# A change to a kernel

A Trainium2 kernel in raw Bass. Each change is traced through the code before it is run; then its result is given, and at the end why.

## The inputs

From the reference program:

~~~python
D_MODEL = 2048
BATCH = 1
SEQ = 256
DEPTH = 1
DEC_BATCH = 8
DEC_SEQ = 1
PAST_LEN = 2048
PAGE_SIZE = 128
HEAD_DIM = 128
N_HEADS = D_MODEL // HEAD_DIM
N_HEADS_SB = N_HEADS // 4
N_HEADS_MEM = 4
N_HEADS_DIL = N_HEADS - N_HEADS_SB - N_HEADS_MEM
W_DIL = N_HEADS_DIL * HEAD_DIM
W_SB = N_HEADS_SB * HEAD_DIM
W_MEM = N_HEADS_MEM * HEAD_DIM
PROJ_W = 3 * W_DIL + 3 * W_SB + W_MEM
DIL_PATTERNS = ((128, 1), (512, 4), (2048, 16))
WIN_MAX = max(w for w, _ in DIL_PATTERNS)
N_MEM = 256
D_FF = ((8 * D_MODEL // 3 + 255) // 256) * 256
ROPE_THETA = 10000.0
RMS_EPS = 1e-6
HALF_STEP = 0.5
Q_BLOCK = 128
ATTN_SCALE = HEAD_DIM ** -0.5
SB_BIAS_INIT = -6.0
POOL_NUM, POOL_DEN = 5, 4
kernel_name = 'hymba_dilated_stickbreak_memory_decoder_step'
~~~

The reference program's inputs, by name, type and shape:

~~~text
x_prompt: float32 [1, 256, 2048]
x_sample: float32 [8, 1, 2048]
mem_prompt: float32 [1, 256, 2048]
cache_win_k: float32 [1, 8, 2048, 8, 128]
cache_win_v: float32 [1, 8, 2048, 8, 128]
cache_sb_k: float32 [1, 160, 128, 4, 128]
cache_sb_v: float32 [1, 160, 128, 4, 128]
cache_mem_k: float32 [1, 8, 256, 4, 128]
cache_mem_v: float32 [1, 8, 256, 4, 128]
page_table: int32 [8, 16]
g_ffn1_pre: float32 [1, 2048]
w_ffn1_gu: float32 [1, 2048, 11264]
w_ffn1_down: float32 [1, 5632, 2048]
g_ffn1_post: float32 [1, 2048]
g_mix_pre: float32 [1, 2048]
w_in: float32 [1, 2048, 5120]
sb_bias: float32 [1, 4]
g_mem: float32 [1, 2048]
w_mem_kv: float32 [1, 2048, 1024]
g_out_a: float32 [1, 1024]
g_out_b: float32 [1, 512]
g_out_m: float32 [1, 512]
w_out: float32 [1, 2048, 2048]
g_mix_post: float32 [1, 2048]
g_ffn2_pre: float32 [1, 2048]
w_ffn2_gu: float32 [1, 2048, 11264]
w_ffn2_down: float32 [1, 5632, 2048]
g_ffn2_post: float32 [1, 2048]
~~~

## The kernel

This version passes the check below. Parts that the changes do not touch are left out, as marked.

~~~python
from contextlib import ExitStack
import numpy as np
import concourse.bass as bass
from concourse import mybir
F32 = mybir.dt.float32
F32R = mybir.dt.float32r
I32 = mybir.dt.int32
ACT = mybir.ActivationFunctionType
ALU = mybir.AluOpType
AX = mybir.AxisListType
P = 128
D_MODEL = 2048
SEQ = 256
DEC = 8
TOK = SEQ + DEC
KT = D_MODEL // P
D_FF = 5632
FF_STEPS = D_FF // 512
PAST = 2048
PAGE = 128
PAGES = PAST // PAGE
HD = 128
H_WIN, H_SB, H_MEM = 8, 4, 4
HEADS = H_WIN + H_SB + H_MEM
W_WIN, W_SB, W_MEM = H_WIN * HD, H_SB * HD, H_MEM * HD
N_MEM = 256
SCALE = HD ** -0.5
EPS = 1e-6
FAR = -1e30
RAW_SLOTS = 4
UNIT_SLOTS = 4
AHEAD = 3
CH_MEM = 0
CH_FFN1 = CH_MEM + 8
CH_IN = CH_FFN1 + 12 * FF_STEPS
CH_OUT = CH_IN + 40
CH_FFN2 = CH_OUT + 16
CH_END = CH_FFN2 + 12 * FF_STEPS
G_MEM, G_PRE1, G_POST1, G_PREM, G_OUT, G_POSTM, G_PRE2, G_POST2 = range(0, 128, 16)
IN_GROUPS = [0, 1, 6, 9, 2, 3, 7, 4, 5, 8]
KB, VA = 8, 12
WIN_PARTS = [(1920, 1, 128), (0, 16, 96), (1536, 4, 96)]
TILES_B = PAGES // 2 + 3 + 1
K_SLOTS = 4
V_SLOTS = 7
V_TILES = DEC * TILES_B
SHARE = 8
def tile_rows(tile):
    k = tile % TILES_B
    return WIN_PARTS[k - PAGES // 2][2] if PAGES // 2 <= k < TILES_B - 1 else P
def sums_ended(tile):
    if tile < 0:
        return []
    b, k = divmod(tile, TILES_B)
    return [2 * b] if k == PAGES // 2 - 1 else [2 * b + 1] if k == TILES_B - 1 else []
def share(i, part=None):
    at = (0, SHARE) if part is None else ((0, 3), (3, 5), (5, SHARE))[part]
    return range(min(SHARE * i + at[0], V_TILES), min(SHARE * i + at[1], V_TILES))
def decoder_step(nc, x_prompt, x_sample, mem_prompt, win_k, win_v, sb_k, sb_v, mem_k, mem_v, page_table,
                 gains, w_gu, w_down, w_in, sb_bias, w_mem_kv, w_out, consts, outs):
    (y_prompt, y_sample, nwk_p, nwv_p, nsk_p, nsv_p, nmk_p, nmv_p, nwk_s, nwv_s, nsk_s, nsv_s) = outs
    with ExitStack() as ctx:
        def sb(name, shape, dt=F32, where=ctx):
            return where.enter_context(nc.sbuf_tensor(name, shape, dt))
        def sem(name):
            return ctx.enter_context(nc.semaphore(name))
        raw = sb("raw", [P, RAW_SLOTS, 4, 512])
        wh = sb("wh", [P, UNIT_SLOTS, 2, 512], F32R)
        wl = sb("wl", [P, UNIT_SLOTS, 2, 512], F32R)
        with ExitStack() as part:
            k_cache = sb("k_cache", [P, K_SLOTS, 1024], F32, part)
        with ExitStack() as part:
            sums = sb("sums", [P, 2, 512], F32, part)
        xT = sb("xT", [P, KT, TOK])
        memkT = sb("memkT", [P, H_MEM, N_MEM])
        memv = sb("memv", [P, 2, W_MEM])
        G = sb("G", [P, P])
        ident = sb("ident", [P, P])
        ones = sb("ones", [P, P])
        tri = sb("tri", [P, P])
        cosT = sb("cosT", [P, TOK])
        sinT = sb("sinT", [P, TOK])
        win_count = sb("win_count", [P, 2, SEQ])
        sb_mask = sb("sb_mask", [P, 2, SEQ])
        part_count = sb("part_count", [P, 3])
        pick = sb("pick", [P, 4, DEC * 4])
        eps = sb("eps", [P, 2])
        r_out = sb("r_out", [P, TOK])
        bias = sb("bias", [P, H_SB])
        pages = sb("pages", [1, DEC * PAGES], I32)
        root = sb("root", [P, TOK])
        r_pre = sb("r_pre", [P, TOK])
        r_post = sb("r_post", [P, TOK])
        sq = sb("sq", [P, 2, TOK])
        acc = sb("acc", [P, 3, TOK])
        with ExitStack() as part:
            xh = sb("xh", [P, KT, TOK], F32R, part)
            xl = sb("xl", [P, KT, TOK], F32R, part)
        with ExitStack() as part:
            v_cache = sb("v_cache", [P, V_SLOTS, 1024], F32, part)
            rows = sb("rows", [P, 2, 512], F32, part)
        with ExitStack() as part:
            out_rows = sb("out_rows", [P, 2, D_MODEL], F32, part)
            out_rows_s = sb("out_rows_s", [DEC, D_MODEL], F32, part)
        xh_space = sb("xh_space", [P, 2 * KT * TOK])
        with ExitStack() as part:
            x_rows = sb("x_rows", [P, 2, D_MODEL], F32, part)
        with ExitStack() as part:
            qT = sb("qT", [P, HEADS, TOK], F32, part)
        y = sb("y", [P, KT, TOK])
        with ExitStack() as part:
            hh = sb("hh", [P, 2, 4, TOK], F32R, part)
            hl = sb("hl", [P, 2, 4, TOK], F32R, part)
            gate = sb("gate", [P, 4, TOK], F32, part)
            hidden = sb("hidden", [P, 4, TOK], F32, part)
        with ExitStack() as part:
            mem_rows = sb("mem_rows", [P, 2, D_MODEL], F32, part)
            memvT = sb("memvT", [P, H_MEM, N_MEM], F32, part)
            mem_out = sb("mem_out", [P, 2, W_MEM], F32, part)
        with ExitStack() as part:
            sb("keys_half", [P, VA * TOK], F32, part)
            zt = sb("zt", [P, 512], F32, part)
            soft = sb("soft", [P, 512], F32, part)
            low = sb("low", [P, 512], F32, part)
            spent = sb("spent", [P, 512], F32, part)
            mask_far = sb("mask_far", [P, 2, SEQ], F32, part)
        kv = sb("kv", [P, 24, TOK])
        with ExitStack() as part:
            xs_rows = sb("xs_rows", [DEC, D_MODEL], F32, part)
            gain_rows = sb("gain_rows", [P, P], F32, part)
        with ExitStack() as part:
            swap = sb("swap", [P, 8, TOK], F32, part)
        v_rows = sb("v_rows", [P, 2, 12 * HD])
        with ExitStack() as part:
            q_s = sb("q_s", [DEC, D_MODEL], F32, part)
        with ExitStack() as part:
            q_rows = sb("q_rows", [P, D_MODEL], F32, part)
        with ExitStack() as part:
# ... lines 139 to 147 left out
        ps = [ctx.enter_context(nc.psum_tensor(f"ps{i}", [P, 512], F32)) for i in range(8)]
        q_scratch = nc.dram_tensor("q_scratch", (DEC, D_MODEL), F32, kind="Internal").ap()
        x_park = nc.dram_tensor("x_park", (P, KT * TOK), F32, kind="Internal").ap()
# ... lines 151 to 156 left out
        NORMS = ["mem", "ffn1", "post1", "mix", "out_a", "out_b", "out_m", "postm", "ffn2", "post2"]
        PREPS = ["mem", "ffn1", "mix", "out", "ffn2"]
# ... lines 159 to 165 left out
        g_done, u_done, d_done = ([sem(f"{n}_done{l}") for l in range(2)] for n in "gud")
        g_read, silu_done, gate_ready, u_read, hh_made, hl_made, y_added = (
            [sem(f"{n}{l}") for l in range(2)]
            for n in ("g_read", "silu_done", "gate_ready", "u_read", "hh_made", "hl_made", "y_added"))
        memp_done, memp_read = sem("memp_done"), sem("memp_read")
        mem_turned, mem_rows_made = sem("mem_turned"), sem("mem_rows_made")
        in_done, in_read = sem("in_done"), sem("in_read")
        out_done, out_read = sem("out_done"), sem("out_read")
        roped, dve_step, act_step, pool_step = sem("roped"), sem("dve_step"), sem("act_step"), sem("pool_step")
        q_turned, q_s_made, q_stored = sem("q_turned"), sem("q_s_made"), sem("q_stored")
# ... lines 176 to 180 left out
        UPDATES = ["mix", "ffn2", "end"]
# ... lines 182 to 200 left out
        def nth(name):
            return NORMS.index(name) + 1
        def unit_of(chunk):
            return 2 * chunk
        def is_sb(h):
            return H_WIN <= h < H_WIN + H_SB
        def per_head(ap, n):
            return ap.rearrange("p (b h) -> p b h", h=n)
        def halves(ap):
            return ap.rearrange("p (b a h) -> p a b h", a=2, h=4)
        def heads_first(ap):
            return ap.rearrange("p h b -> p b h")
        def over_heads(t, n):
            return t[:].rearrange("p (a t) -> p a t", a=1).to_broadcast([P, n, TOK])
        def take_rows(eng, r):
            t, q = r % 3, r // 3
            dst = out_rows[:, t] if t < 2 else out_rows_s
            dst, src = dst[:, 512 * q:512 * q + 512], ps[r % 8][0:P if t < 2 else DEC, :]
            eng.wait_ge(y_turned, r + 1)
            if r % 2 == 0:
                eng.activation(dst, src, ACT.Copy).then_inc(y_rows_made[0], 1)
            else:
                eng.tensor_copy(dst, src).then_inc(y_rows_made[1], 1)
        block = ctx.enter_context(nc.Block())
        @block.sync
        def _(sp):
            def load_const(tile, src):
                sp.dma_start(tile, src).then_inc(const_loaded, 16)
            def load_chunk(n, slot, src, first=False):
                if not first:
                    sp.wait_ge(lo_made, 2 * n - 6)
                sp.dma_start(raw[:, slot], src).then_inc(w_loaded[slot], 16)
            for tile, src in ((gain_rows, gains), (ident, consts["ident"]), (ones, consts["ones"])):
                sp.dma_start(tile[:], src).then_inc(first_loaded, 16)
            for t in range(2):
                sp.dma_start(mem_rows[:, t], mem_prompt[0, P * t:P * t + P]).then_inc(mem_loaded, 16)
            wmem = w_mem_kv[0].rearrange("(k p) n -> p k n", p=P)
            for n in range(4):
                load_chunk(n, n, wmem[:, 4 * n:4 * n + 4, 0:512], first=True)
            for t in range(2):
                sp.dma_start(x_rows[:, t], x_prompt[0, P * t:P * t + P]).then_inc(rows_loaded, 16)
            sp.dma_start(xs_rows[:], x_sample[:, 0]).then_inc(rows_loaded, 16)
            load_const(tri[:], consts["tri"])
            load_const(cosT[:], consts["cos"])
            load_const(sinT[:], consts["sin"])
            load_const(win_count[:], consts["win_count"])
# ... lines 247 to 253 left out
            def ffn(l, base):
                wgu = w_gu[l][0].rearrange("(k p) n -> p k n", p=P)
                wdn = w_down[l][0].rearrange("(k p) n -> p k n", p=P)
                def gate_up(i, n):
                    for half in range(2):
                        for c in range(4):
                            load_chunk(n + 4 * half + c, c,
                                       wgu[:, 4 * c:4 * c + 4, bass.ds(i * 512 + half * D_FF, 512)])
                def down(i, n):
                    for q in range(4):
                        load_chunk(n + q, q, wdn[:, bass.ds(i * 4, 4), 512 * q:512 * q + 512])
                gate_up(0, base)
                for pair in range(0, (FF_STEPS - 1) // 2):
                    i = pair * 2 + 1
                    for a in range(2):
                        gate_up(i + a, i * 12 + (base - 4 + 12 * a))
                        down(i + (a - 1), i * 12 + (base + 4 + 12 * a))
                down(FF_STEPS - 1, base + 12 * FF_STEPS - 4)
            ffn(0, CH_FFN1)
            win_ = w_in[0].rearrange("(k p) n -> p k n", p=P)
            wout = w_out[0].rearrange("(k p) n -> p k n", p=P)
            def load_in(n):
                g, c = divmod(n, 4)
                if n < 40:
                    src, col = win_, IN_GROUPS[g]
                else:
                    src, col = wout, g - 10
                load_chunk(CH_IN + n, c, src[:, 4 * c:4 * c + 4, 512 * col:512 * col + 512])
            def load_tile(b, k, dst, done, pool, window, memory):
                if k < PAGES // 2:
                    for j in range(2):
                        page = sp.value_load(pages[0:1, bass.ds(b * PAGES + (2 * k + j), 1)])
                        sp.dma_start(dst[:, 512 * j:512 * j + 512],
                                     pool[0][bass.ds(page, 1)].rearrange("a p h d -> p (a h d)")
                                     ).then_inc(done, 16)
                elif k < TILES_B - 1:
                    at, step, n = WIN_PARTS[k - PAGES // 2]
                    src = window[0][bass.ds(b, 1)][:, at:at + step * (n - 1) + 1:step]
                    sp.dma_start(dst[0:n], src.rearrange("a p h d -> p (a h d)")).then_inc(done, 32)
                else:
                    src = memory[0][bass.ds(b, 1)].rearrange("a (t p) h d -> p (a t) (h d)", p=P)
                    sp.dma_start(dst.rearrange("p (t n) -> p t n", t=2), src).then_inc(done, 32)
            def load_queries(b, head, n, s):
                sp.dma_start(q_rows[:, HD * head:HD * (head + n)],
                             q_scratch[b:b + 1, HD * head:HD * (head + n)].to_broadcast([P, HD * n])
                             ).then_inc(s, 16)
            for n in range(12):
                load_in(n)
            sp.wait_ge(squared["mix"], KT)
            sp.wait_ge(xl_ready["mix"], KT)
            sp.dma_start(x_park, xT[:].rearrange("p k t -> p (k t)")).then_inc(x_parked, 16)
            sp.wait_ge(const_loaded, 16 * 9)
            for n in range(12, 16):
                load_in(n)
            sp.wait_ge(x_parked, 16)
            for k in range(K_SLOTS):
                load_tile(0, k, k_cache[:, k], k_loaded[k], sb_k, win_k, mem_k)
            for n in range(16, 16 + 6):
                load_in(n)
            sp.wait_ge(q_stored, 16)
            n = 16 + 6
            for b in range(DEC):
                for k in range(TILES_B):
                    if k == 0:
                        sp.wait_ge(k_used, b * TILES_B + PAGES // 2)
                        load_queries(b, H_WIN, H_SB, q_loaded[0])
                    if k == PAGES // 2:
                        sp.wait_ge(k_used, b * TILES_B + TILES_B)
                        load_queries(b, H_WIN + H_SB, H_MEM, q_loaded[1])
                        load_queries(b, 0, H_WIN, q_loaded[1])
                    if b > 0 or k >= K_SLOTS:
                        sp.wait_ge(k_used, (b + 1) * TILES_B + k - K_SLOTS + 1)
                        load_tile(b, k, k_cache[:, k % K_SLOTS], k_loaded[k % K_SLOTS], sb_k, win_k, mem_k)
                    if k % 4 == 3 and n < 42:
                        load_in(n)
                        n += 1
            sp.wait_ge(unit_used, unit_of(CH_IN + 40))
            load_in(42)
            load_in(43)
            for tile in range(V_TILES):
                if tile >= V_SLOTS:
                    sp.wait_ge(v_weighed, tile - V_SLOTS + 1)
                load_tile(tile // TILES_B, tile % TILES_B, v_cache[:, tile % V_SLOTS], v_loaded[tile % V_SLOTS],
                          sb_v, win_v, mem_v)
            sp.wait_ge(v_weighed, V_TILES)
            sp.wait_ge(sum_picked, 2 * DEC)
            sp.dma_start(xT[:].rearrange("p k t -> p (k t)"), x_park).then_inc(x_back, 16)
            for n in range(44, 56):
                load_in(n)
            ffn(1, CH_FFN2)
            for r in range(12):
                t, q = r % 3, r // 3
                sp.wait_ge(y_rows_made[r % 2], r // 2 + 1)
                if t < 2:
                    dst, src = y_prompt[0, P * t:P * t + P, 512 * q:512 * q + 512], out_rows[:, t]
                else:
                    dst, src = y_sample[:, 0, 512 * q:512 * q + 512], out_rows_s
                sp.dma_start(dst, src[:, 512 * q:512 * q + 512]).then_inc(y_stored, 16)
            sp.wait_ge(y_stored, 16 * 12)
        @block.tensor
        def _(pe):
            def unit(v, slot, rh, rl, k0, bank, width, first, last, done=None, guard=None):
                pe.wait_ge(lo_made, v + 1)
                for j in range(4):
                    if first and guard is not None:
                        guard(j)
                    out = ps[bank + j][:, 0:width]
                    for kk in range(2):
                        w_hi = wh[:, slot, kk, P * j:P * j + P]
                        w_lo = wl[:, slot, kk, P * j:P * j + P]
                        pe.matmul(out, w_hi, rh(k0 + kk), start=first and kk == 0, stop=False)
                        pe.matmul(out, w_hi, rl(k0 + kk), start=False, stop=False)
                        mm = pe.matmul(out, w_lo, rh(k0 + kk), start=False, stop=last and kk == 1)
                    if last and j < 3:
                        mm.then_inc(done, 1)
                mm.then_inc(unit_used, 1)
            def group(v, width, bank, done, guard, ready=None):
                for c in range(8):
                    if ready is not None:
                        pe.wait_ge(ready, 2 * c + 2)
                    unit(v + c, c % UNIT_SLOTS, lambda k: xh[:, k, 0:width], lambda k: xl[:, k, 0:width],
                         2 * c, bank, width, c == 0, c == 7, done, guard)
            def sum_partitions(name, bank, a=0, width=TOK):
                pe.wait_ge(squared[name], {"out_a": H_WIN, "out_b": H_SB, "out_m": H_MEM}.get(name, KT))
                pe.matmul(ps[bank][:, 0:width], ones[:], acc[:, a, 0:width], start=True, stop=True
                          ).then_inc(summed, 1)
            pe.wait_ge(first_loaded, 16 * 3)
            pe.transpose(ps[7][:, 0:P], gain_rows[:], ident[:]).then_inc(gains_turned, 1)
            pe.wait_ge(mem_loaded, 32)
            for k in range(KT):
                if k >= 4:
                    pe.wait_ge(turn_read, k - 3)
                for t in range(2):
                    mm = pe.transpose(ps[k % 4][:, P * t:P * t + P], mem_rows[:, t, P * k:P * k + P], ident[:])
                mm.then_inc(turned, 1)
            pe.wait_ge(gains_ready, 1)
            group(0, N_MEM, 4, memp_done, None, xl_ready["mem"])
            pe.wait_ge(turn_read, KT)
            sum_partitions("mem", 0, width=N_MEM)
            pe.wait_ge(rooted, nth("mem"))
            group(8, N_MEM, 0, memp_done, None)
            pe.wait_ge(rows_loaded, 48)
            pe.wait_ge(memp_read, 4)
            for k in range(KT):
                if k >= 4:
                    pe.wait_ge(turn_read, KT + k - 3)
                out = ps[4 + k % 4]
                for t in range(2):
                    pe.transpose(out[:, P * t:P * t + P], x_rows[:, t, P * k:P * k + P], ident[:])
                pe.transpose(out[:, SEQ:TOK], xs_rows[:, P * k:P * k + P], ident[0:DEC, 0:DEC]
                             ).then_inc(turned, 1)
            pe.wait_ge(memp_read, 8)
            for i, src in enumerate((memkT, memvT)):
                for t in range(2):
                    for h in range(H_MEM):
                        mm = pe.transpose(ps[2 * i + t][:, P * h:P * h + P], src[:, h, P * t:P * t + P], ident[:])
                    mm.then_inc(mem_turned, 1)
            def ffn(l, base, name, guard_g, guard_u, bank_free):
                u0 = unit_of(base)
                def gate_up(s, v):
                    def g_guard(j):
                        pe.wait_ge(g_read[l], (s - 1) * 4 + (j + 1))
                        pe.wait_ge(y_added[l], s * 16 + (j + 1 - 8))
                    def u_guard(j):
                        pe.wait_ge(u_read[l], (s - 1) * 4 + (j + 1))
                        pe.wait_ge(y_added[l], s * 16 + (j + 1 - 4))
                    group(v, TOK, 0, g_done[l], g_guard)
                    group(v + 8, TOK, 4, u_done[l], u_guard)
                def down(i, par, v, end=False):
                    def guard(q, j):
                        if q >= 2:
                            pe.wait_ge(y_added[l], i * 16 + (16 + 4 * (q - 2) + j + 1))
                        elif end:
                            pe.wait_ge(y_added[l], i * 16 + (8 + 4 * q + j + 1))
                        else:
                            pe.wait_ge((g_read[l], u_read[l])[q], i * 4 + (4 + j + 1))
                    pe.wait_ge(hl_made[l], i * 4 + 4)
                    for q in range(4):
                        for c in range(2):
                            unit(v + (2 * q + c), (2 * q + c) % UNIT_SLOTS,
                                 lambda k: hh[:, par, k], lambda k: hl[:, par, k],
                                 2 * c, 4 * (q % 2), TOK, c == 0, c == 1, d_done[l], lambda j: guard(q, j))
                group(u0, TOK, 0, g_done[l], guard_g, xl_ready[name])
                bank_free()
                sum_partitions(name, 7)
                pe.wait_ge(rooted, nth(name))
                group(u0 + 8, TOK, 4, u_done[l], guard_u)
                for pair in range(0, (FF_STEPS - 1) // 2):
                    i = pair * 2 + 1
                    for a in range(2):
                        v = i * 24 + (u0 - 8 + 24 * a)
                        gate_up(i + a, v)
                        down(i + (a - 1), a % 2, v + 16)
                down(FF_STEPS - 1, (FF_STEPS - 1) % 2, u0 - 8 + 24 * FF_STEPS, end=True)
                pe.wait_ge(y_added[l], 16 + 16 * FF_STEPS)
                sum_partitions(("post1", "post2")[l], 0)
            def wait_one(j, s, n):
                if j == 0:
                    pe.wait_ge(s, n)
            ffn(0, CH_FFN1, "ffn1", lambda j: wait_one(j, mem_rows_made, 4), lambda j: None,
                lambda: pe.wait_ge(turn_read, 2 * KT))
            u_in = unit_of(CH_IN)
            def in_group(g, par, guard=None):
                def before_last(j):
                    pe.wait_ge(in_read, (g - 2) * 4 + (j + 1))
                group(g * 8 + u_in, TOK, 4 * par, in_done, before_last if guard is None else guard,
                      xl_ready["mix"] if isinstance(g, int) and g == 0 else None)
            pe.wait_ge(rooted, nth("post1"))
            in_group(0, 0, lambda j: None)
            sum_partitions("mix", 7)
            in_group(1, 1, lambda j: wait_one(j, rooted, nth("mix")))
            for g in range(2, 5):
                in_group(g, g % 2)
            pe.wait_ge(roped, 1)
            pe.wait_ge(in_read, 16)
            for b in range(4):
                for h in range(4):
                    mm = pe.transpose(ps[4 + b][0:DEC, HD * h:HD * h + HD], qT[:, 4 * b + h, SEQ:TOK], ident[:])
                mm.then_inc(q_turned, 1)
            in_group(5, 1, lambda j: pe.wait_ge(q_s_made, j + 1))
            for pair in range(0, 2):
                for a in range(2):
                    in_group(pair * 2 + (6 + a), a)
            pe.wait_ge(roped, 2)
            pe.wait_ge(in_read, 40)
            pe.wait_ge(kv_scaled, 24)
            for r in range(18):
                if r >= 4:
                    pe.wait_ge(kv_rows_made, r - 3)
                out, grp, t = ps[r % 4], r // 3, r % 3
                for h in range(4):
                    src = kv[:, 4 * grp + h]
                    if t < 2:
                        mm = pe.transpose(out[:, HD * h:HD * h + HD], src[:, P * t:P * t + P], ident[:])
                    else:
                        mm = pe.transpose(out[0:DEC, HD * h:HD * h + HD], src[:, SEQ:TOK], ident[:])
                mm.then_inc(kv_turned, 1)
            pe.wait_ge(new_prod, 2)
            pe.matmul(ps[6][:, 0:64], ones[:], small[:, 0, 0:64], start=True, stop=True).then_inc(new_score, 1)
            pe.wait_ge(s_spent, 1)
            pe.matmul(ps[5][:], tri[:], spent[:], start=True, stop=False, skip_group_check=True)
            pe.wait_ge(pages_summed, 5)
            page = DEC * H_SB
            pe.matmul(ps[5][:, 0:512 - page], ones[:], soft[:, page:512], start=False, stop=True,
                      skip_group_check=True).then_inc(s_rem, 1)
            pe.wait_ge(p_ready, 3)
            for c in range(3):
                pe.matmul(ps[4][:, 0:64], ones[:], zw[:, 2 * c:2 * c + 2].rearrange("p a b h -> p b a h"), start=c == 0, stop=c == 2)
            for c in range(2):
                mm = pe.matmul(ps[4][:, 64:96], ones[:], zm[:, c], start=c == 0, stop=c == 1)
            mm.then_inc(den_done, 1)
            def score(i):
                h, bank = i, i % 2
                if i >= 2:
                    pe.wait_ge(s_free if i - 2 < H_WIN + H_SB else e_made, i - 1)
                if H_WIN <= h < H_WIN + H_SB:
                    for t in range(2):
                        mm = pe.matmul(ps[bank][:, SEQ * t:SEQ * t + SEQ],
                                       kv[:, KB + h - H_WIN, P * t:P * t + P], qT[:, h, 0:SEQ],
                                       start=True, stop=True)
                else:
                    keys = kv[:, h, 0:SEQ] if h < H_WIN else memkT[:, h - H_WIN - H_SB]
                    for t in range(2):
                        mm = pe.matmul(ps[bank][:, SEQ * t:SEQ * t + SEQ], qT[:, h, P * t:P * t + P], keys,
                                       start=True, stop=True)
                mm.then_inc(scored, 1)
            def turn(i):
                h, bank = i, 2 + i % 2
                if i >= 2:
                    pe.wait_ge(pt_made, i - 1)
                pe.wait_ge(b_done, i + 1)
                if H_WIN <= h < H_WIN + H_SB:
                    out = ps[bank]
                    pe.matmul(out[:, 0:SEQ], tri[:], spent[:, 0:SEQ], start=True, stop=False)
                    pe.matmul(out[:, 0:SEQ], ones[:], spent[:, SEQ:512], start=False, stop=True)
                    mm = pe.matmul(out[:, SEQ:512], tri[:], spent[:, SEQ:512], start=True, stop=True)
                else:
                    for kt in range(2):
                        for qt in range(2):
                            mm = pe.transpose(ps[bank][:, SEQ * kt + P * qt:SEQ * kt + P * qt + P],
                                              sm[:, i % 2, qt, P * kt:P * kt + P], ident[:])
                mm.then_inc(c_made, 1)
            def weigh(i):
                h = i
                if i >= 1:
                    pe.wait_ge(o_read, i)
                pe.wait_ge(pt_made, i + 1)
                for kt in range(2):
                    if h < H_WIN + H_SB:
                        val = v_rows[:, kt, HD * h:HD * h + HD]
                    else:
                        at = HD * (h - H_WIN - H_SB)
                        val = memv[:, kt, at:at + HD]
                    mm = pe.matmul(ps[4][:, 0:SEQ], val, pT[:, i % 2, kt], start=kt == 0, stop=kt == 1)
                mm.then_inc(o_done, 1)
            pe.wait_ge(kv_rows_made, 18)
            score(0)
            score(1)
            pe.wait_ge(banks_open, 1)
            def weigh_values(tile):
                b, k = divmod(tile, TILES_B)
                n = tile_rows(tile)
                pe.wait_ge(v_loaded[tile % V_SLOTS], 32 * (tile // V_SLOTS + 1))
                if k == 0 and b >= 1:
                    pe.wait_ge(sum_taken, 2 * b - 1)
                if k == PAGES // 2 and b >= 1:
                    pe.wait_ge(sum_taken, 2 * b)
                for j in range(2):
                    values = v_cache[0:n, tile % V_SLOTS, 512 * j:512 * j + 512]
                    if k < PAGES // 2:
                        bank, q, first, last = 5, (2 * k + j) % 4, k < 2, k >= PAGES // 2 - 2
                        by = zsb[:, 2 * k + j].rearrange("p b h -> p (b h)")
                    elif k < TILES_B - 1:
                        c = k - PAGES // 2
                        bank, q, first, last = 6, j, c == 0, c == 2
                        by = zw[0:n, 2 * c + j].rearrange("p b h -> p (b h)")
                    else:
                        bank, q, first, last = 6, 2 + j, True, True
                        by = zm[:, j].rearrange("p b h -> p (b h)")
                    mm = pe.matmul(ps[bank][32 * q:32 * q + 32, :], by, values, start=first, stop=last)
                mm.then_inc(v_weighed, 1)
            def pick_sums(tile):
                for number in sums_ended(tile):
                    pe.wait_ge(sum_taken, number + 1)
                    b = number // 2
                    heads = range(H_WIN, H_WIN + H_SB) if number % 2 == 0 else [*range(H_WIN), *range(H_WIN + H_SB, HEADS)]
                    for h in heads:
                        kind = 0 if number % 2 == 0 else 1 + h // 4 if h < H_WIN else 3
                        at = HD * (h % 4)
                        mm = pe.matmul(ps[7][:, DEC * h + b:DEC * h + b + 1], sums[:, number % 2, at:at + HD],
                                       pick[:, kind, 4 * b + h % 4:4 * b + h % 4 + 1], start=True, stop=True)
                    mm.then_inc(sum_picked, 1)
            pe.wait_ge(p_ready, 3)
            pe.wait_ge(s_weight, 1)
            for i in range(HEADS):
                for part in range(2):
                    for tile in share(i, part):
                        weigh_values(tile)
                        pick_sums(tile - 2)
                if i >= 1:
                    weigh(i - 1)
                if i + 2 < HEADS:
                    score(i + 2)
                for tile in share(i, 2):
                    weigh_values(tile)
                    pick_sums(tile - 2)
                    if tile == V_TILES - 1:
                        pick_sums(tile - 1)
                        pick_sums(tile)
                turn(i)
            weigh(HEADS - 1)
            pe.wait_ge(sample_sq, 3)
            for i, name in enumerate(("out_a", "out_b", "out_m")):
                sum_partitions(name, i, a=i)
            u_out = unit_of(CH_OUT)
            for g in range(4):
                def guard(j):
                    if g == 0:
                        pe.wait_ge(o_read, HEADS)
                    elif g == 1:
                        wait_one(j, rooted, nth("out_m"))
                    else:
                        pe.wait_ge(out_read, 4 * (g - 2) + j + 1)
                group(u_out + 8 * g, TOK, 4 * ((g + 1) % 2), out_done, guard, xl_ready["out"] if g == 0 else None)
            pe.wait_ge(out_read, 16)
            sum_partitions("postm", 0)
            ffn(1, CH_FFN2, "ffn2", lambda j: wait_one(j, rooted, nth("postm")), lambda j: None, lambda: None)
            pe.wait_ge(rooted, nth("post2"))
            for r in range(12):
                t, q = r % 3, r // 3
                if t == 0:
                    pe.wait_ge(x_ready["end"], 4 * q + 4)
                if r >= 8:
                    pe.wait_ge(y_rows_made[r % 2], (r - 8) // 2 + 1)
                for k in range(4):
                    src = xT[:, 4 * q + k]
                    if t < 2:
                        mm = pe.transpose(ps[r % 8][:, P * k:P * k + P], src[:, P * t:P * t + P], ident[:])
                    else:
                        mm = pe.transpose(ps[r % 8][0:DEC, P * k:P * k + P], src[:, SEQ:TOK], ident[:])
                mm.then_inc(y_turned, 1)
        @block.scalar
        def _(act):
            def split(c, i=0, per=24):
                if isinstance(i, int):
                    c, i = i * per + c, 0
                    if c >= unit_of(CH_END):
                        return
                raw_slot = (c // 2) % RAW_SLOTS
                if c % 2 == 0:
                    act.wait_ge(w_loaded[raw_slot], i * (per // 8 * 16) + 16 * (c // 8 + 1))
                if c >= UNIT_SLOTS or not isinstance(i, int):
                    act.wait_ge(unit_used, i * per + (c - UNIT_SLOTS + 1))
                act.activation(wh[:, c % UNIT_SLOTS], raw[:, raw_slot, 2 * (c % 2):2 * (c % 2) + 2], ACT.Copy
                               ).then_inc(hi_made, 1)
            def upper(name, k, ready, n, gain):
                act.wait_ge(ready, n)
                src = qT if name == "out" else xT
                width = N_MEM if name == "mem" else TOK
                scale = 1.0 if gain is None else G[:, gain + k:gain + k + 1]
                act.activation(xh[:, k, 0:width], src[:, k, 0:width], ACT.Copy, scale=scale
                               ).then_inc(xh_ready[name], 1)
            def take_root(name, bank, size, before, half=False, width=TOK):
                act.wait_ge(summed, nth(name))
                if before is not None:
                    act.wait_ge(r_ready, nth(before))
                f = 4.0 if half else 1.0
                act.activation(root[:, 0:width], ps[bank][:, 0:width], ACT.Sqrt, scale=f / size,
                               bias=eps[:, 1:2] if half else eps[:, 0:1]).then_inc(rooted, 1)
            def square(name, k, src, ready=None, n=0):
                if ready is not None:
                    act.wait_ge(ready, n)
                if k >= 2:
                    act.wait_ge(squared[name], k - 1)
                act.activation(sq[:, k % 2], src[:, k], ACT.Square).then_inc(sq_made[name], 1)
            def squares_behind(name, c):
                if c >= 1:
                    for k in (2 * c - 2, 2 * c - 1):
                        square(name, k, xT)
            act.wait_ge(eps_ready, 2)
            act.wait_ge(gains_ready, 1)
            for c in range(AHEAD):
                split(c)
            for c in range(8):
                for k in (2 * c, 2 * c + 1):
                    upper("mem", k, turn_read, k + 1, G_MEM)
                split(c + AHEAD)
            take_root("mem", 0, D_MODEL, None, width=N_MEM)
            for c in range(8, 16):
                split(c + AHEAD)
            for i in range(4):
                act.wait_ge(mem_turned, i + 1)
                dst = mem_out[:, i] if i < 2 else memv[:, i - 2]
                act.activation(dst, ps[i][:], ACT.Copy).then_inc(mem_rows_made, 1)
            def ffn(l, base, name, ready, ready_n, gain, before):
                u0 = unit_of(base)
                def silu(s):
                    for j in range(4):
                        act.wait_ge(g_read[l], s * 4 + (j + 1))
                        act.activation(gate[:, j], gate[:, j], ACT.Silu).then_inc(silu_done[l], 1)
                def upper_h(s, par):
                    for j in range(4):
                        act.wait_ge(u_read[l], s * 4 + (j + 1))
                        act.activation(hh[:, par, j], hidden[:, j], ACT.Copy).then_inc(hh_made[l], 1)
                for c in range(8):
                    for k in (2 * c, 2 * c + 1):
                        upper(name, k, ready, ready_n + k + 1, gain)
                    split(u0 + c + AHEAD)
                    if name != "ffn1":
                        squares_behind(name, c)
                if name != "ffn1":
                    squares_behind(name, 8)
                take_root(name, 7, D_MODEL, before)
                silu(0)
                for c in range(8, 16):
                    split(u0 + c + AHEAD)
                upper_h(0, 0)
                for pair in range(0, (FF_STEPS - 1) // 2):
                    i = pair * 2 + 1
                    for a in range(2):
                        at = u0 - 8 + 24 * a + AHEAD
                        for c in range(8):
                            split(at + c, i)
                        silu(i + a)
                        for c in range(8, 16):
                            split(at + c, i)
                        upper_h(i + a, (1 + a) % 2)
                        for c in range(16, 24):
                            split(at + c, i)
                post = ("post1", "post2")[l]
                for q in range(4):
                    for c in range(2):
                        split(u0 - 8 + 24 * FF_STEPS + 2 * q + c + AHEAD)
                    if q >= 1:
                        for k in range(4 * q - 4, 4 * q):
                            square(post, k, y, y_added[l], 16 * FF_STEPS + k + 1)
                for k in range(12, 16):
                    square(post, k, y, y_added[l], 16 * FF_STEPS + k + 1)
                take_root(("post1", "post2")[l], 0, D_MODEL, name, half=True)
            act.wait_ge(xl_ready["mem"], KT)
            act.wait_ge(unit_used, 16)
# ... lines 735 to 745 left out
            def take_kv(g, par):
                for j in range(4):
                    if j < 3:
                        act.wait_ge(in_done, g * 3 + (j + 1))
                    else:
                        act.wait_ge(unit_used, g * 8 + (u_in + 8))
                    act.activation(kv[:, bass.ds(g * 4 + (j - 16), 1)].rearrange("p a t -> p (a t)"),
                                   ps[4 * par + j][:, 0:TOK], ACT.Copy).then_inc(in_read, 1)
# ... lines 754 to 782 left out
            def softplus_neg(first):
                act.wait_ge(act_step, first)
                act.activation(soft[:], zt[:], ACT.Abs).then_inc(act_step, 1)
                act.wait_ge(act_step, first + 1)
                act.activation(soft[:], soft[:], ACT.Exp, scale=-1.0).then_inc(act_step, 1)
                act.wait_ge(act_step, first + 2)
                act.activation(soft[:], soft[:], ACT.Ln, bias=1.0).then_inc(s_soft, 1)
# ... lines 790 to 845 left out
            def take_output(i):
                act.wait_ge(o_done, i + 1)
                act.activation(qT[:, i, 0:SEQ], ps[4][:, 0:SEQ], ACT.Copy
                               ).then_inc(o_read, 1)
            def take_sums(tile):
                for number in sums_ended(tile):
                    act.wait_ge(v_weighed, tile + 1)
                    if number >= 2:
                        act.wait_ge(sum_picked, number - 1)
                    act.activation(sums[:, number % 2], ps[5 + number % 2][:], ACT.Copy).then_inc(sum_taken, 1)
            exps(0)
            def values_summed(i, part):
                for tile in share(i, part):
                    take_sums(tile - 1)
                    if tile == V_TILES - 1:
                        take_sums(tile)
# ... lines 862 to 886 left out
            for g in range(1, 4):
                for c in range(8):
                    split(u_out + 8 * g + c + AHEAD)
                    if c % 2 == 1:
                        k = 4 * g - 4 + c // 2
                        square("postm", k, y, out_read, k + 1)
            for k in range(12, 16):
                square("postm", k, y, out_read, k + 1)
            take_root("postm", 0, D_MODEL, "out_m")
            ffn(1, CH_FFN2, "ffn2", x_ready["ffn2"], 0, G_PRE2, "postm")
# ... lines 897 to 899 left out
        def _(dve):
            steps = 0
            def step(ins):
                nonlocal steps
                ins.then_inc(dve_step, 1)
                steps += 1
            def settle():
                dve.wait_ge(dve_step, steps)
            def split(c, i=0, per=24):
                if isinstance(i, int):
                    c, i = i * per + c, 0
                    if c >= unit_of(CH_END):
                        return
                dve.wait_ge(hi_made, i * per + (c + 1))
                part = slice(2 * (c % 2), 2 * (c % 2) + 2)
                dve.tensor_tensor(wl[:, c % UNIT_SLOTS], raw[:, (c // 2) % RAW_SLOTS, part],
                                  wh[:, c % UNIT_SLOTS].bitcast(F32), ALU.subtract).then_inc(lo_made, 1)
            def lower(name, k, gain):
                dve.wait_ge(xh_ready[name], k + 1)
                src = qT if name == "out" else xT
                width = N_MEM if name == "mem" else TOK
                up = xh[:, k, 0:width].bitcast(F32)
                if gain is None:
                    dve.tensor_tensor(xl[:, k, 0:width], src[:, k, 0:width], up, ALU.subtract
                                      ).then_inc(xl_ready[name], 1)
                else:
                    dve.scalar_tensor_tensor(out=xl[:, k, 0:width], in0=src[:, k, 0:width],
                                             scalar=G[:, gain + k:gain + k + 1], in1=up,
                                             op0=ALU.mult, op1=ALU.subtract).then_inc(xl_ready[name], 1)
            def invert(name, dst, width=TOK):
                dve.wait_ge(rooted, nth(name))
                dve.reciprocal(dst[:, 0:width], root[:, 0:width]).then_inc(r_ready, 1)
            def block_ready(j, done, group, last_unit):
                if j < 3:
                    dve.wait_ge(done, group * 3 + (j + 1))
                else:
                    dve.wait_ge(unit_used, last_unit + 1)
# ... lines 937 to 966 left out
            def update_pair(name, c, gain):
                if c < 8:
                    for k in (2 * c, 2 * c + 1):
                        dve.scalar_tensor_tensor(out=y[:, k], in0=y[:, k], scalar=G[:, gain + k:gain + k + 1],
                                                 in1=r_post[:], op0=ALU.mult, op1=ALU.mult
                                                 ).then_inc(y_scaled[name], 1)
            def ffn(l, base, name, gain, post_gain, then, bring_in=None):
                u0 = unit_of(base)
                def take_gate(s, v):
                    for j in range(4):
                        block_ready(j, g_done[l], s, v + 7)
                        dve.tensor_tensor(gate[:, j], ps[j][:, 0:TOK], r_pre[:], ALU.mult).then_inc(g_read[l], 1)
                def take_up(s, v, par):
                    def rest(j):
                        dve.wait_ge(hh_made[l], s * 4 + (j + 1))
                        dve.tensor_tensor(hl[:, par, j], hidden[:, j], hh[:, par, j].bitcast(F32), ALU.subtract
                                          ).then_inc(hl_made[l], 1)
# ... lines 984 to 991 left out
                def take_down(i, q, v):
                    for j in range(4):
                        b = 4 * q + j
                        block_ready(j, d_done[l], i * 4 + q, v + 2 * q + 1)
                        dve.wait_ge(y_added[l], i * 16 + (b + 1))
                        dve.tensor_tensor(y[:, b], y[:, b], ps[4 * (q % 2) + j][:, 0:TOK], ALU.add
                                          ).then_inc(y_added[l], 1)
                if bring_in is not None:
                    bring_in(0)
# ... lines 1001 to 1014 left out
                take_up(0, u0, 0)
                for pair in range(0, (FF_STEPS - 1) // 2):
                    i = pair * 2 + 1
                    for a in range(2):
# ... lines 1019 to 1026 left out
                        for q in range(4):
                            split(at + 16 + 2 * q + AHEAD, i)
                            split(at + 17 + 2 * q + AHEAD, i)
                            take_down(i + (a - 1), q, v + 16)
                v = u0 - 8 + 24 * FF_STEPS
                for q in range(4):
                    split(v + 2 * q + AHEAD)
                    split(v + 2 * q + 1 + AHEAD)
                    take_down(FF_STEPS - 1, q, v)
                invert(then, r_post)
                dve.wait_ge(r_ready, nth(then))
# ... lines 1038 to 1048 left out
            def take_projection(g, a, dst, at):
                for j in range(4):
                    block_ready(j, in_done, g + a, g * 8 + (u_in + 8 * a + 7))
                    dve.tensor_tensor(dst[:, bass.ds(at + j, 1)].rearrange("p a t -> p (a t)"),
                                      ps[4 * a + j][:, 0:TOK], r_pre[:], ALU.mult).then_inc(in_read, 1)
# ... lines 1054 to 1062 left out
            def rope(x):
                step(dve.tensor_copy(swap[0:64], x[64:128]))
                step(dve.tensor_copy(swap[64:128], x[0:64]))
                settle()
                step(dve.tensor_tensor(swap[:], swap[:], over_heads(sinT, 8), ALU.mult))
                step(dve.tensor_tensor(x, x, over_heads(cosT, 8), ALU.mult))
                settle()
                dve.tensor_tensor(x, x, swap[:], ALU.add).then_inc(roped, 1)
# ... lines 1071 to 1082 left out
                    def dot(n, at, q_head, col):
                        keys = k_cache[0:n, slot, at:at + HD]
                        return dve.tensor_tensor_reduce(keys, keys, q_rows[0:n, HD * q_head:HD * q_head + HD],
                                                        1.0, 0.0, ALU.mult, ALU.add, zb[0:n, col:col + 1])
# ... lines 1087 to 1215 left out
            def remaining(i):
                dve.wait_ge(c_made, i + 1)
                dve.tensor_tensor(low[:], low[:], ps[2 + i % 2][:], ALU.subtract).then_inc(s_arg, 1)
            def mask_weights(i):
                dve.wait_ge(s_weight, 2 + i - H_WIN)
                out = pT[:, i % 2].rearrange("p t q -> p (t q)")
                dve.tensor_tensor(out, out, sb_mask[:].rearrange("p t s -> p (t s)"), ALU.mult
                                  ).then_inc(pt_made, 1)
# ... lines 1224 to 1256 left out
            def normed(c):
                if c in (0, H_WIN // 2, (H_WIN + H_SB) // 2):
                    a = 0 if c == 0 else 1 if c == H_WIN // 2 else 2
                    dve.wait_ge(rooted, nth("out_a") + a)
                    dve.reciprocal(r_heads[a][:], r_heads[a][:]).then_inc(r_ready, 1)
                    dve.wait_ge(r_ready, nth("out_a") + a)
                if c < 8:
                    for h in (2 * c, 2 * c + 1):
                        r = r_heads[0 if h < H_WIN else 1 if h < H_WIN + H_SB else 2]
                        dve.scalar_tensor_tensor(out=qT[:, h], in0=qT[:, h],
                                                 scalar=G[:, G_OUT + h:G_OUT + h + 1], in1=r[:],
                                                 op0=ALU.mult, op1=ALU.mult).then_inc(x_ready["out"], 1)
# ... lines 1269 to 1277 left out
            for g in range(4):
# ... lines 1279 to 1281 left out
                for j in range(4):
                    block_ready(j, out_done, g, u_out + 8 * g + 7)
                    dve.tensor_copy(y[:, 4 * g + j], ps[4 * ((g + 1) % 2) + j][:, 0:TOK]).then_inc(out_read, 1)
            invert("postm", r_post)
            dve.wait_ge(r_ready, nth("postm"))
# ... lines 1287 to 1292 left out
        def _(pool):
            steps = 0
            def settled(ins):
                nonlocal steps
                ins.then_inc(pool_step, 1)
                steps += 1
                pool.wait_ge(pool_step, steps)
# ... lines 1300 to 1313 left out
            def add_square(name, k, before):
                if k == 0:
                    pool.wait_ge(summed, nth(before))
                pool.wait_ge(sq_made[name], k + 1)
                if k == 0:
                    pool.tensor_copy(acc[:, 0], sq[:, 0]).then_inc(squared[name], 1)
                else:
                    pool.wait_ge(squared[name], k)
                    pool.tensor_tensor(acc[:, 0], acc[:, 0], sq[:, k % 2], ALU.add).then_inc(squared[name], 1)
            def update(name, before=None):
                for k in range(KT + 4):
                    if k < KT:
                        pool.wait_ge(y_scaled[name], k + 1)
                        pool.tensor_tensor(xT[:, k], xT[:, k], y[:, k], ALU.add).then_inc(x_ready[name], 1)
                    if before is not None and k % 2 == 1 and k >= 5:
                        add_square(name, k - 5, before)
                        add_square(name, k - 4, before)
            def store(dst, src, s=stored):
                pool.dma_start(dst, src).then_inc(s, 16)
# ... lines 1333 to 1350 left out
            pool.wait_ge(turned, 2 * KT)
            pool.memset(y[:], 0.0).then_inc(y_added[0], 16)
            squares("ffn1", xT, tiles, lambda k: pool.wait_ge(turn_read, KT + k + 1), before="mem")
            pool.wait_ge(mem_rows_made, 4)
# ... lines 1355 to 1357 left out
            def ffn(l):
                for s in range(0, FF_STEPS):
                    for j in range(4):
                        pool.wait_ge(silu_done[l], s * 4 + (j + 1))
                        pool.tensor_tensor(gate[:, j], gate[:, j], r_pre[:], ALU.mult).then_inc(gate_ready[l], 1)
# ... lines 1363 to 1368 left out
            def split(c, i=0):
                pool.wait_ge(hi_made, i * 16 + (c + 1))
                part = slice(2 * (c % 2), 2 * (c % 2) + 2)
                pool.tensor_tensor(wl[:, c % UNIT_SLOTS], raw[:, (c // 2) % RAW_SLOTS, part],
                                   wh[:, c % UNIT_SLOTS].bitcast(F32), ALU.subtract).then_inc(lo_made, 1)
            def scale_kv(g, block):
                for j in range(4):
                    pool.wait_ge(in_read, g * 4 + (j + 1))
                    x = kv[:, bass.ds(block + j, 1)].rearrange("p a t -> p (a t)")
                    pool.tensor_tensor(x, x, r_pre[:], ALU.mult).then_inc(kv_scaled, 1)
# ... lines 1379 to 1417 left out
            update("ffn2", "postm")
            pool.memset(y[:], 0.0).then_inc(y_added[1], 16)
            ffn(1)
            for k in range(KT):
# ... lines 1422 to 1426 left out
def shape_constants():
# ... lines 1428 to 1437 left out
    before = (s.T < q.T).astype(f)
# ... lines 1439 to 1446 left out
    return {
        "ident": np.eye(P, dtype=f),
        "ones": np.ones((P, P), f),
        "tri": (p[:, None] > p[None, :]).astype(f),
# ... lines 1451 to 1457 left out
def kernel(x_prompt, x_sample, mem_prompt, cache_win_k, cache_win_v, cache_sb_k, cache_sb_v,
# ... lines 1459 to 1467 left out
    def given(name, a):
        a = _np.ascontiguousarray(a)
        arrays[name] = a
        return nc.dram_tensor(name, a.shape, _mybir.dt.from_np(a.dtype), kind="ExternalInput").ap()
# ... lines 1472 to 1486 left out
    outs = [nc.dram_tensor(f"out_{i}", s, _mybir.dt.float32, kind="ExternalOutput").ap()
# ... lines 1488 to 1492 left out
~~~

## The check

Each version is built for the chip and then run in the instruction-level simulator with its race detector on. The run must end, and the outputs must be finite and agree with the reference within bounds. A version can fail by a data race, a semaphore race, a deadlock, NaN or inf, wrong values, a read of memory that it has not written, or a refusal by the build. The simulator fills memory that was never written with NaN and refuses most reads of bytes that still belong to an earlier tile.

## Change 1, to the kernel above

~~~diff
--- before.py
+++ after.py
@@ -30,6 +30,7 @@
 RAW_SLOTS = 4
 UNIT_SLOTS = 4
 AHEAD = 3
+FIRST_FILL, SECOND_FILL = 24, 32
 CH_MEM = 0
 CH_FFN1 = CH_MEM + 8
 CH_IN = CH_FFN1 + 12 * FF_STEPS
@@ -377,6 +378,9 @@
                 pe.wait_ge(squared[name], {"out_a": H_WIN, "out_b": H_SB, "out_m": H_MEM}.get(name, KT))
                 pe.matmul(ps[bank][:, 0:width], ones[:], acc[:, a, 0:width], start=True, stop=True
                           ).then_inc(summed, 1)
+            def stay_busy(n, bank):
+                for _ in range(n):
+                    pe.matmul(ps[bank][:, 0:TOK], ident[:], cosT[:], start=True, stop=True)
             pe.wait_ge(first_loaded, 16 * 3)
             pe.transpose(ps[7][:, 0:P], gain_rows[:], ident[:]).then_inc(gains_turned, 1)
             pe.wait_ge(mem_loaded, 32)
@@ -445,8 +449,12 @@
                         gate_up(i + a, v)
                         down(i + (a - 1), a % 2, v + 16)
                 down(FF_STEPS - 1, (FF_STEPS - 1) % 2, u0 - 8 + 24 * FF_STEPS, end=True)
+                pe.wait_ge(y_added[l], 16 + 16 * FF_STEPS - 4)
+                stay_busy(FIRST_FILL, 1)
                 pe.wait_ge(y_added[l], 16 + 16 * FF_STEPS)
                 sum_partitions(("post1", "post2")[l], 0)
+                if l == 0:
+                    stay_busy(SECOND_FILL, 1)
             def wait_one(j, s, n):
                 if j == 0:
                     pe.wait_ge(s, n)
@@ -615,8 +623,11 @@
                     else:
                         pe.wait_ge(out_read, 4 * (g - 2) + j + 1)
                 group(u_out + 8 * g, TOK, 4 * ((g + 1) % 2), out_done, guard, xl_ready["out"] if g == 0 else None)
+            pe.wait_ge(out_read, 12)
+            stay_busy(FIRST_FILL, 5)
             pe.wait_ge(out_read, 16)
             sum_partitions("postm", 0)
+            stay_busy(SECOND_FILL, 1)
             ffn(1, CH_FFN2, "ffn2", lambda j: wait_one(j, rooted, nth("postm")), lambda j: None, lambda: None)
             pe.wait_ge(rooted, nth("post2"))
             for r in range(12):
~~~

### Trace

1. The diff, hunk by hunk.
 - Constants `FIRST_FILL, SECOND_FILL = 24, 32`.
 - `stay_busy(n, bank)`: n matmuls into `ps[bank][:, 0:264]`, stationary `ident`, moving `cosT`, no increment.
 - End of `ffn`: wait `y_added[l]` at 16 + 176 - 4 = 188, 24 fills in bank 1; after the sum, 32 fills in bank 1 when `l == 0`.
 - After the output projection: wait `out_read` 12, 24 fills in bank 5; after the postm sum, 32 fills in bank 1.

2. Operands. `ident` is [128,128], `cosT` [128,264], both F32 in SBUF. The output is 264 fp32, 1056 bytes of a 2048-byte bank. `sum_partitions` already issues an F32 matmul of width `TOK` from `acc`. The form is legal, and SBUF does not grow.

3. Is bank 1 free at the first fill? `memset(y[:], 0.0).then_inc(y_added[0], 16)` gives 16; each `take_down` adds one per block, 16 per step over 11 steps, ending at 192. In the last step i = 10, blocks 0 to 11 bring it from 176 to 188. Block 9 is q = 2, j = 1, read from `ps[1]`; its increment gives 186. At 188 banks 0 to 3 have all been read. The remaining blocks 12 to 15 use `4 * (q % 2) + j` = 4 to 7. VectorE may still read there while TensorE fills bank 1, but the banks differ. VectorE makes these increments on its own compute instructions, in order, so 188 cannot be met by an unfinished earlier block. This also holds for `l = 1`.

4. Does a later fill touch a reader? The post1 sum writes bank 0 after 192, and ScalarE `take_root` reads bank 0; the 32 fills are in bank 1. `in_group(0, 0)` follows `rooted`, and its first product on bank 1 has `start=first and kk == 0`. By the Trainium skill's PSUM page that clears the bank's written bits and overwrites, so the fill values do not enter the projection. TensorE matmuls complete in program order, which orders the two writes. For `l = 1` the transposes come later and overwrite.

5. Output projection. Groups g = 0, 1, 2, 3 use bases 4, 0, 4, 0. `out_read` 12 means groups 0 to 2 are copied, hence bank 5's last reader is done; group 3 is read from banks 0 to 3. At 16 bank 1 is read as well, so the postm fills in it are free. `ffn(1)` restarts bank 1 with a start flag. No PSUM conflict.

6. Can the waits hang? Both counts are on the way to existing waits of 192 and 16, with no TensorE work needed in between: all `down` and output products are already issued. They close by arithmetic.

7. Who writes `cosT`, and what orders that before the first fill in `ffn(0)`? The writer is `load_const(cosT[:], consts["cos"])`, an SP DMA whose only increment is `const_loaded`. TensorE up to this fill waits on `first_loaded`, `mem_loaded`, `rows_loaded` and compute counts. `first_loaded` covers only gain_rows, ident and ones; `ident` is thus safe.

8. Does another chain bring `const_loaded` to TensorE? SP's printed `sp.wait_ge(const_loaded, 16 * 9)` comes after waits for `squared["mix"]` and `xl_ready["mix"]`, which follow post1, so it is too late for this fill. The printed `rope` use of `cosT` belongs after the projections. Parts of the VectorE, ScalarE and Pool streams before this point are left out; an indirect wait there cannot be settled from the printed lines.

9. Could later weight DMAs on SP order it? `w_loaded` leads through ScalarE to TensorE, and those loads are issued after `cosT`. The Trainium skill's DMA page says completion is not FIFO per issuing engine and that only the transfer's own full count shows its data has landed. Issue order therefore gives no edge. By elapsed time the bytes will have landed, so NaN is unlikely, but nothing printed orders the accesses.

10. The later fills follow SP's 16 * 9 wait and the loads behind it, reaching TensorE through `k_loaded` users and weights; those are ordered. The one open access is the first `cosT` read in `ffn(0)`. PSUM, counts and deadlock all close. The forecast is a data race between the `cosT` load and that matmul, with a remaining chance that an unprinted wait orders it.

Verdict before the run: it fails with a data race (chance of passing: 40 in 100).

### Result

The version passed the check. It also gave the right result on a Trainium2 chip.

## Why change 1 passed

A near version failed with a data race:

~~~text
PsumBankConflict: PSUM bank conflict (core 0): DVE READ(ps1) and the earlier PE WRITE(ps1) both use PSUM bank 1, partitions 0-31, and nothing orders them: the earlier instruction is PE instruction #10112 and engine DVE is only synchronized with PE instructions through #10096.
Prior Instruction I-14038 :  PE Matmult out=[dt.float32@ps1_set:[[512, 128], [1, 264]]] in=[dt.float32@cosT_set:[[264, 128], [1, 264]], dt.float32@ident_set:[[128, 128], [1, 128]]] start_tensor_calc=True stop_tensor_calc=True tile_size=(128, 128) tile_position=(0, 0) 
[cut]
~~~

From that version to this one:

~~~diff
--- before.py
+++ after.py
@@ -379,7 +379,7 @@
                 pe.matmul(ps[bank][:, 0:width], ones[:], acc[:, a, 0:width], start=True, stop=True
                           ).then_inc(summed, 1)
-            def stay_busy(n):
+            def stay_busy(n, bank):
                 for _ in range(n):
-                    pe.matmul(ps[1][:, 0:TOK], ident[:], cosT[:], start=True, stop=True)
+                    pe.matmul(ps[bank][:, 0:TOK], ident[:], cosT[:], start=True, stop=True)
             pe.wait_ge(first_loaded, 16 * 3)
             pe.transpose(ps[7][:, 0:P], gain_rows[:], ident[:]).then_inc(gains_turned, 1)
@@ -451,9 +451,9 @@
                 down(FF_STEPS - 1, (FF_STEPS - 1) % 2, u0 - 8 + 24 * FF_STEPS, end=True)
                 pe.wait_ge(y_added[l], 16 + 16 * FF_STEPS - 4)
-                stay_busy(FIRST_FILL)
+                stay_busy(FIRST_FILL, 1)
                 pe.wait_ge(y_added[l], 16 + 16 * FF_STEPS)
                 sum_partitions(("post1", "post2")[l], 0)
                 if l == 0:
-                    stay_busy(SECOND_FILL)
+                    stay_busy(SECOND_FILL, 1)
             def wait_one(j, s, n):
                 if j == 0:
@@ -625,8 +625,8 @@
                 group(u_out + 8 * g, TOK, 4 * ((g + 1) % 2), out_done, guard, xl_ready["out"] if g == 0 else None)
             pe.wait_ge(out_read, 12)
-            stay_busy(FIRST_FILL)
+            stay_busy(FIRST_FILL, 5)
             pe.wait_ge(out_read, 16)
             sum_partitions("postm", 0)
-            stay_busy(SECOND_FILL)
+            stay_busy(SECOND_FILL, 1)
             ffn(1, CH_FFN2, "ffn2", lambda j: wait_one(j, rooted, nth("postm")), lambda j: None, lambda: None)
             pe.wait_ge(rooted, nth("post2"))
~~~

The place most easily broken is the fill after `pe.wait_ge(out_read, 12)`. Output group g = 3 has base `4 * ((g + 1) % 2)` = 0, so its results lie in banks 0 to 3. At 12 only groups 0 to 2 are surely copied, and VectorE may still be reading `ps[1]` through `dve.tensor_copy(y[:, 4 * g + j], ...)`. `stay_busy(FIRST_FILL, 5)` writes bank 5 instead, whose last copy (g = 2, j = 1) is the tenth.

The near version sent this fill to bank 1. Its message pairs a `DVE READ(ps1)` with a TensorE write whose inputs are `cosT` and `ident`, in bank 1. It does not say which fill, but the repair changes the bank of this fill alone; the ffn fills wait for at least 188 (bank 1 was read at 186) and the last fills wait for `out_read` 16, and both stay in bank 1 in the version that passed. The deciding rule, that two engines need an order on one bank and quadrant, is in the message and the Trainium skill's PSUM page.

`cosT` is ordered too. The DMA page says a semaphore increment lands after every earlier write from that SDMA engine. `cosT` and the later weight chunks span 128 partitions, so likely all 16 engines, and the chunks' full counts reach TensorE through `w_loaded`, `hi_made` and `lo_made`. Whether the checker relies on this edge or another is not shown.

The trace in hindsight. The forecast was wrong. Step 9 failed: "Issue order therefore gives no edge." It took the DMA page's warning that completion is not FIFO as covering every pair. The page's counterexample is a later transfer on one engine after an earlier one on 16. Here `load_chunk` follows `load_const(cosT[:], consts["cos"])` on the same queue, both over 128 partitions, and `unit` waits on `lo_made`, which depends on the full `w_loaded` count. Reading the strongly ordered write rule with those shapes closes the doubt.

Step 10 is also false in saying that the later fills follow SP's `16 * 9` wait. The 32 fills under `if l == 0` come before `rooted` for post1 is consumed, and SP's wait needs `xl_ready["mix"]`, which comes later. They are covered by the same chain as the first fill.

Steps 3 to 5 close the bank risk correctly, including bank 5 at `out_read` 12. The suspected `cosT` read raised no fault in the passing run.

To carry over. When filler matmuls are added before a group is fully copied out, work out which banks that group still has to be read from. For an input loaded earlier on the same queue, check whether a later load's full count on the same SDMA engines already covers it.
